# A change to a kernel

A Trainium2 kernel in Tile. Each change is traced through the code before it is run; then its result is given, and at the end why.

## The inputs

From the reference program:

~~~python
D_MODEL = 1024
BATCH = 1
SEQ = 512
DEPTH = 2
N_MIXERS = 2
N_SSD = (DEPTH + 1) // 2
N_GMLP = DEPTH // 2
SSD_EXPAND = 2
SSD_INNER = SSD_EXPAND * D_MODEL
SSD_HEADDIM = 64
SSD_HEADS = SSD_INNER // SSD_HEADDIM
SSD_GROUPS = 8
SSD_STATE = 128
SSD_CONV_DIM = SSD_INNER + 2 * SSD_GROUPS * SSD_STATE
SSD_IN_DIM = 2 * SSD_INNER + 2 * SSD_GROUPS * SSD_STATE + SSD_HEADS
CONV_K = 4
CHUNK = 128
DT_MIN = 0.001
DT_MAX = 0.1
GMLP_INNER = 2 * D_MODEL
GMLP_GROUPS = 16
GMLP_GROUP_DIM = GMLP_INNER // GMLP_GROUPS
GMLP_CHUNK = 128
FFN_DIM = int(math.ceil((8 * D_MODEL / 3) / 256) * 256)
PLE_DIM = 256
RMS_EPS = 1e-6
LN_EPS = 1e-5
kernel_name = 'hybrid_ssd_gmlp_trunk'
_first_inputs = setup_inputs
_narrow_inputs = setup_inputs
~~~

The reference program's inputs, by name, type and shape:

~~~text
x: float32 [1, 512, 1024]
p: float32 [2, 1, 512, 256]
norm_mix: float32 [2, 1024]
norm_ffn: float32 [2, 1024]
ssd_w_in: float32 [1, 1024, 6176]
ssd_conv_w: float32 [1, 4, 4096]
ssd_conv_b: float32 [1, 4096]
ssd_dt_bias: float32 [1, 32]
ssd_a_log: float32 [1, 32]
ssd_d: float32 [1, 32]
ssd_norm_w: float32 [1, 2048]
ssd_w_out: float32 [1, 2048, 1024]
gmlp_w_in: float32 [1, 1024, 4096]
gmlp_b_in: float32 [1, 4096]
gmlp_ln_w: float32 [1, 2048]
gmlp_ln_b: float32 [1, 2048]
gmlp_w_s: float32 [1, 16, 128, 128]
gmlp_b_s: float32 [1, 16, 128]
gmlp_w_out: float32 [1, 2048, 1024]
ffn_w_gate: float32 [2, 1024, 2816]
ffn_w_up: float32 [2, 1024, 2816]
ffn_w_down: float32 [2, 2816, 1024]
ple_w_proj: float32 [2, 256, 1024]
ple_norm: float32 [2, 1024]
ple_gate_norm: float32 [2, 1024]
ple_w_gate: float32 [2, 1024, 1024]
final_norm: float32 [1024]
~~~

## The kernel

This version passes the check below.

~~~python
from contextlib import ExitStack
import concourse.bass as bass
import concourse.tile as tile
from concourse import mybir
from concourse.masks import make_identity
from concourse._compat import with_exitstack
F32 = mybir.dt.float32
F32R = mybir.dt.float32r
AF = mybir.ActivationFunctionType
ALU = mybir.AluOpType
P = 128
S = 512
DM = 1024
KD = DM // P
FF = 2816
NCH = 4
SI = 2048
RMS_EPS = 1e-6
LN_EPS = 1e-5
PRI = 400
def f32(ap):
    return ap.bitcast(F32)
class Weights:
    def __init__(self, tc, raw_pool, hl_pool, ahead=2):
        self.tc, self.nc, self.raw_pool, self.hl_pool, self.ahead = tc, tc.nc, raw_pool, hl_pool, ahead
        self.raws, self.units = [], []
        self.loaded = self.split = self.taken = 0
        self.tiles = {}
    def add(self, dmas, views):
        r = len(self.raws)
        self.raws.append([dmas, None])
        for v in views:
            self.units.append((r, v))
    def _load(self, r):
        while self.loaded <= min(r, len(self.raws) - 1):
            raw = self.raw_pool.tile([P, 2048], F32, tag="wraw", name=f"wraw{self.loaded}")
            for dst, src in self.raws[self.loaded][0]:
                self.nc.sync.dma_start(out=dst(raw), in_=src)
            self.raws[self.loaded][1] = raw
            self.loaded += 1
    def _split(self, i):
        nc = self.nc
        while self.split <= min(i, len(self.units) - 1):
            n = self.split
            r, view = self.units[n]
            self._load(r + 1)
            src = view(self.raws[r][1])
            a, b = src.shape[1], src.shape[2]
            hi = self.hl_pool.tile([P, 1024], F32R, tag="whi", name=f"whi{n}")
            lo = self.hl_pool.tile([P, 1024], F32R, tag="wlo", name=f"wlo{n}")
            hi = hi[:, : a * b].rearrange("p (a b) -> p a b", b=b)
            lo = lo[:, : a * b].rearrange("p (a b) -> p a b", b=b)
            nc.scalar.activation(hi, src, AF.Copy)
            (nc.vector if n > 1 else nc.gpsimd).tensor_tensor(lo, src, f32(hi), op=ALU.subtract)
            self.tiles[n] = (hi, lo)
            self.split += 1
    def get(self, n=1, ahead=None):
        i = self.taken
        with self.tc.high_priority(offset=min(PRI, 50 * i)):
            self._split(i + max(n, self.ahead) if ahead is None else i + n - 1 + ahead)
        self.taken += n
        return [self.tiles.pop(i + j) for j in range(n)]
@with_exitstack
def trunk(ctx: ExitStack, tc: tile.TileContext, x, p, norm_mix, norm_ffn, ssd_w_in, ssd_conv_w,
          ssd_conv_b, ssd_dt_bias, ssd_a_log, ssd_d, ssd_norm_w, ssd_w_out, gmlp_w_in, gmlp_b_in,
          gmlp_ln_w, gmlp_ln_b, gmlp_w_s, gmlp_b_s, gmlp_w_out, ffn_w_gate, ffn_w_up, ffn_w_down,
          ple_w_proj, ple_norm, ple_gate_norm, ple_w_gate, final_norm, out):
    nc = tc.nc
    act = nc.scalar.activation
    tt = nc.vector.tensor_tensor
    stt = nc.vector.scalar_tensor_tensor
    mm = nc.tensor.matmul
    cp = ctx.enter_context(tc.tile_pool(name="cp", bufs=1))
    hp = ctx.enter_context(tc.tile_pool(name="hp", bufs=1))
    raw_pool = ctx.enter_context(tc.tile_pool(name="wr", bufs=2))
    hl_pool = ctx.enter_context(tc.tile_pool(name="wh", bufs=3))
    wk = ctx.enter_context(tc.tile_pool(name="wk", bufs=1))
    psp = ctx.enter_context(tc.tile_pool(name="psp", bufs=8, space=bass.MemoryType.PSUM))
    names = iter(range(10**6))
    BUFS = {"zs": 4, "acc": 2, "xsT": 4, "BT": 1, "CT": 2, "Btok": 1, "xdt": 2, "xdd": 1,
            "prev": 1, "x3": 1, "csb": 2, "lm": 2, "cbm": 1, "eb": 2, "u": 2, "sq": 2, "rs": 2}
    def work(tag, dt=F32):
        return wk.tile([P, S], dt, tag=tag, name=f"{tag}_{next(names)}", bufs=BUFS[tag])
    def slot(tag, dt=F32):
        return hp.tile([P, S], dt, tag=tag, name=f"{tag}_{next(names)}")
    sets = ["x", "g"]
    def xslot(k):
        return slot(f"{sets[0]}h{k}", F32R), slot(f"{sets[0]}l{k}", F32R)
    def gslot(k):
        return slot(f"{sets[1]}h{k}", F32R), slot(f"{sets[1]}l{k}", F32R)
    def bank():
        return psp.tile([P, S], F32, tag="ps", name=f"ps_{next(names)}")
    W = Weights(tc, raw_pool, hl_pool)
    def add_cols(src, col, kb, cols, units=None):
        v = src.rearrange("(k p) n -> p k n", p=P)
        W.add([(lambda t, kb=kb, cols=cols: t[:, : kb * cols].rearrange("p (k n) -> p k n", n=cols),
                v[:, :, col : col + cols])],
              [lambda t, kb=kb, cols=cols, m=m: t[:, : kb * cols].rearrange("p (k n) -> p k n", n=cols)
               [:, :, m * P : (m + 1) * P] for m in range(cols // P)])
    def add_proj(i):
        v = ple_w_proj[i].rearrange("(k p) n -> p k n", p=P)
        W.add([(lambda t: t.rearrange("p (k n) -> p k n", n=DM), v)],
              [lambda t, m=m: t.rearrange("p (k n) -> p k n", n=DM)[:, :, m * S : (m + 1) * S] for m in range(2)])
    def add_rows(src, row, kb):
        v = src[row * P : (row + kb) * P].rearrange("(k p) n -> p k n", p=P)
        W.add([(lambda t: t.rearrange("p (k n) -> p k n", n=DM), v)],
              [lambda t, m=m: t.rearrange("p (k n) -> p k n", n=DM)[:, :, m * S : (m + 1) * S] for m in range(2)])
    def add_halves(src, col, n):
        for j in range(n):
            for h2 in range(2):
                v = src[h2 * S : (h2 + 1) * S, col + j * S : col + (j + 1) * S]
                W.add([(lambda t: t.rearrange("p (k n) -> p k n", n=S), v.rearrange("(k p) n -> p k n", p=P))],
                      [lambda t, m=m: t.rearrange("p (k n) -> p k n", n=S)[:, 2 * m : 2 * m + 2] for m in range(2)])
    w_in0 = ssd_w_in[0]
    w_in0v = w_in0.rearrange("(k p) n -> p k n", p=P)
    def add_ffn(i):
        for part in FFN_PARTS:
            for j in range(part[0], part[1], 2):
                if i and j == 8:
                    add_proj(1)
                add_cols(ffn_w_gate[i], j * P, KD, 256)
                add_cols(ffn_w_up[i], j * P, KD, 256)
            kb = part[1] - part[0]
            for m in range(4):
                add_cols(ffn_w_down[i][part[0] * P : part[1] * P], m * 256, kb, 256)
    FFN_PARTS = ((0, 8), (8, 16), (16, 22))
    def add_dt():
        v128 = lambda t: t[:, :1024].rearrange("p (k n) -> p k n", n=P)
        W.add([(lambda t: v128(t)[:, :, :32], w_in0v[:, :, 6144:6176]),
               (lambda t: v128(t)[:, :, 32:], w_in0v[:, :, 6048:6144])], [v128])
    def add_group(g):
        W.add([(lambda t: t.rearrange("p (k n) -> p k n", n=256)[:, :, :P], w_in0v[:, :, 4096 + g * P : 4096 + (g + 1) * P]),
               (lambda t: t.rearrange("p (k n) -> p k n", n=256)[:, :, P:], w_in0v[:, :, 5120 + g * P : 5120 + (g + 1) * P])],
              [lambda t, m=m: t.rearrange("p (k n) -> p k n", n=256)[:, :, m * P : (m + 1) * P] for m in range(2)])
        if g == 5:
            for m in range(4):
                add_cols(ssd_w_out[0][0:1024], m * 256, 8, 256)
        if g == 0:
            add_dt()
        add_cols(w_in0, 2048 + g * 256, KD, 256)
        add_cols(w_in0, g * 256, KD, 256)
    for g in range(8):
        add_group(g)
    for m in range(4):
        add_cols(ssd_w_out[0][1024:1792], m * 256, 6, 256)
    add_proj(0)
    add_rows(ssd_w_out[0], 14, 2)
    add_ffn(0)
    for m in range(4):
        add_cols(ple_w_gate[0], m * 256, KD, 256)
    add_halves(gmlp_w_in[0], 2048, 4)
    for half in range(2):
        for j in range(4):
            add_cols(gmlp_w_in[0], half * 1024 + j * 256, KD, 256)
        for m in range(4):
            add_cols(gmlp_w_out[0][half * 1024 : (half + 1) * 1024], m * 256, 8, 256)
    add_ffn(1)
    add_halves(ple_w_gate[1], 0, 2)
    ident = cp.tile([P, P], F32, name="ident")
    make_identity(nc, ident)
    ones = cp.tile([P, P], F32, name="ones")
    nc.vector.memset(ones, 1.0)
    ones_r = cp.tile([P, P], F32R, name="ones_r")
    nc.vector.tensor_copy(ones_r, ones)
    U = cp.tile([P, P], F32, name="U")
    nc.gpsimd.memset(U, 1.0)
    nc.gpsimd.affine_select(out=U, in_=U, pattern=[[1, P]], compare_op=ALU.is_ge, fill=0.0, base=0, channel_multiplier=-1)
    Lm = work("x3")[:, :P]
    nc.gpsimd.memset(Lm, 1.0)
    nc.gpsimd.affine_select(out=Lm, in_=Lm, pattern=[[-1, P]], compare_op=ALU.is_gt, fill=0.0, base=0, channel_multiplier=1)
    eps6 = cp.tile([P, 1], F32, name="eps6")
    nc.vector.memset(eps6, RMS_EPS)
    eps5 = cp.tile([P, 1], F32, name="eps5")
    nc.vector.memset(eps5, LN_EPS)
    rowN, rowA, rowB, rowC = work("csb")[:, :P], work("Btok")[:, :P], work("cbm")[:, :P], work("prev")[:, :P]
    nc.scalar.dma_start(out=rowN[:16], in_=norm_mix.rearrange("i (b q) -> (i b) q", q=P))
    x_tok = []
    for c in range(NCH):
        a, b = slot(f"gh{2 * c}"), slot(f"gh{2 * c + 1}")
        nc.sync.dma_start(out=a, in_=x[0, c * P : (c + 1) * P, :S])
        nc.sync.dma_start(out=b, in_=x[0, c * P : (c + 1) * P, S:])
        x_tok.append((a, b))
    W._load(0)
    q = nc.sync
    q.dma_start(out=rowA, in_=ssd_conv_w[0].rearrange("j (b q) -> (j b) q", q=P))
    nc.vector.memset(rowB[:32], 0.0)
    for dst, src in (((16, 32), norm_ffn.rearrange("i (b q) -> (i b) q", q=P)),
                     ((32, 64), ssd_conv_b[0].rearrange("(b q) -> b q", q=P)),
                     ((64, 80), ssd_norm_w[0].rearrange("(b q) -> b q", q=P)),
                     ((80, 96), ple_norm.rearrange("i (b q) -> (i b) q", q=P)),
                     ((112, 128), ple_gate_norm.rearrange("i (b q) -> (i b) q", q=P))):
        q.dma_start(out=rowB[dst[0] : dst[1]], in_=src)
    d2 = cp.tile([P, 2], F32, name="d2")
    q.dma_start(out=d2[96:112], in_=ssd_d[0].rearrange("(b h) -> b h", h=2))
    nc.vector.tensor_copy(rowB[96:112].rearrange("b (h e) -> b h e", e=64),
                          d2[96:112].unsqueeze(2).to_broadcast([16, 2, 64]))
    dtb = cp.tile([P, 32], F32, name="dtb")
    q.dma_start(out=dtb, in_=ssd_dt_bias.partition_broadcast(P).rearrange("q o h -> q (o h)"))
    for dst, src in (((0, 8), final_norm.rearrange("(b q) -> b q", q=P)),
                     ((8, 24), gmlp_b_in[0, 0:2048].rearrange("(b q) -> b q", q=P)),
                     ((24, 40), gmlp_ln_w[0].rearrange("(b q) -> b q", q=P)),
                     ((40, 56), gmlp_ln_b[0].rearrange("(b q) -> b q", q=P))):
        q.dma_start(out=rowC[dst[0] : dst[1]], in_=src)
    p_tok = [None, None]
    def load_p(i, t):
        for j in range(2):
            nc.gpsimd.dma_start(
                out=t[j].rearrange("q (c d) -> q c d", d=256),
                in_=p[i, 0, j * 256 : (j + 1) * 256].rearrange("(c q) d -> q c d", q=P))
        p_tok[i] = t
    def tr(ps, src):
        nc.tensor.transpose(ps, src, ident)
    pcols = cp.tile([P, 4, P], F32, name="pcols")
    def mm3(ps, wh, wl, xh, xl, start, stop):
        mm(ps, wh, xh, start=start, stop=False)
        mm(ps, wh, xl, start=False, stop=False)
        mm(ps, wl, xh, start=False, stop=stop)
    def split(src, hi, lo):
        act(hi, src, AF.Copy)
        tt(lo, src, f32(hi), op=ALU.subtract)
    def stat(accum, eps, tag="BT"):
        hi, lo = work(tag, F32R), work("rs", F32R)
        split(accum, hi, lo)
        ps = bank()
        mm(ps, ones_r, lo, start=True, stop=False)
        mm(ps, ones_r, hi, start=False, stop=True)
        rs = work("rs")
        act(rs, ps, AF.Sqrt, bias=eps)
        nc.vector.reciprocal(rs, rs)
        return rs
    def rstd_tok(accum, eps=eps6):
        t = wk.tile([P, NCH, 2], F32, tag="rt", name=f"rt_{next(names)}", bufs=4)
        ps = bank()
        for c in range(NCH):
            mm(ps[:, 2 * c : 2 * c + 2], accum[:, c * P : (c + 1) * P], ones[:, :2], start=True, stop=True)
        flat = t.rearrange("q c o -> q (c o)")
        act(flat, ps[:, : 2 * NCH], AF.Sqrt, bias=eps)
        nc.vector.reciprocal(flat, flat)
        return t
    def on_rows(t, copy=nc.scalar.copy):
        ps = bank()
        for c in range(NCH):
            tr(ps[:, c * P : (c + 1) * P], t[:, c, 0:1].to_broadcast([P, P]))
        rs = work("rs")
        copy(rs, ps)
        return rs
    def embed_p(i, spare):
        for kb in range(2):
            ps = bank()
            for c in range(NCH):
                tr(ps[:, c * P : (c + 1) * P], p_tok[i][c // 2][:, (c % 2) * 256 + kb * P : (c % 2) * 256 + (kb + 1) * P])
            t = work("acc")
            nc.vector.tensor_copy(t, ps)
            split(t, *spare[kb])
    def ple_embed(i, spare):
        (ph, pl) = zip(*spare)
        E, accum = [], None
        for m2 in range(2):
            (wh, wl), = W.get()
            for mi in range(4):
                m = m2 * 4 + mi
                ps = bank()
                for k in range(2):
                    mm3(ps, wh[:, k, mi * P : (mi + 1) * P], wl[:, k, mi * P : (mi + 1) * P], ph[k], pl[k], k == 0, k == 1)
                e = slot(f"e{m}")
                nc.vector.tensor_scalar_mul(e, ps, pcol(80 + i * 8 + m))
                if accum is None:
                    accum = work("eb")
                    act(accum, ps, AF.Square, scale=1.0 / 32)
                else:
                    sq = work("sq")
                    act(sq, ps, AF.Square, scale=1.0 / 32)
                    nc.gpsimd.tensor_tensor(accum, accum, sq, op=ALU.add)
                E.append(e)
        def finish():
            rs = stat(accum, eps6)
            for m in range(8):
                nc.gpsimd.tensor_tensor(E[m], E[m], rs, op=ALU.mult)
            yield
        return E, finish()
    def sq_accum(src, accum, k, scale=1.0 / 32):
        sq = work("sq")
        act(sq, src, AF.Square, scale=scale)
        if accum is None:
            return sq
        nc.gpsimd.tensor_tensor(sq, sq, accum, op=ALU.add)
        return sq
    def pcol(n):
        return pcols[:, 1, n : n + 1]
    def pcolC(n):
        return pcols[:, 2, n : n + 1]
    def pcolN(n):
        return pcols[:, 3, n : n + 1]
    def to_columns(j, rows, n):
        ps = bank()
        nc.tensor.transpose(ps[:, :n], rows[:n], ident[:n, :n])
        nc.vector.tensor_copy(pcols[:, j, :n], ps[:, :n])
    H = [None] * KD
    Xh, Xl = [None] * KD, [None] * KD
    ss = cp.tile([P, NCH], F32, name="ss")
    ss2 = cp.tile([P, NCH, 2], F32, name="ss2")
    rtok = cp.tile([P, NCH, 1], F32, name="rtok")
    to_columns(3, rowN, 16)
    xT = [bank() for _ in range(KD - 1)]
    def tr_x(ps, k, c):
        tr(ps[:, c * P : (c + 1) * P], x_tok[c][k // 4][:, (k % 4) * P : (k % 4 + 1) * P])
    for c in range(NCH):
        one = slice(c, c + 1)
        stt(slot("e6"), x_tok[c][0], 1.0 / DM, x_tok[c][0], op0=ALU.mult, op1=ALU.mult, accum_out=ss2[:, c, 0:1])
        act(slot("e7"), x_tok[c][1], AF.Square, scale=1.0 / 32, accum_out=ss2[:, c, 1:2])
        tt(ss[:, one], ss2[:, c, 0:1], ss2[:, c, 1:2], op=ALU.add)
        act(rtok[:, c], ss[:, one], AF.Sqrt, bias=eps6)
        nc.vector.reciprocal(rtok[:, c], rtok[:, c])
        for k in range(KD - 1):
            tr_x(xT[k], k, c)
    rs = on_rows(rtok, nc.vector.tensor_copy)
    for k in range(KD):
        if k == KD - 1:
            xT.append(bank())
            for c in range(NCH):
                tr_x(xT[k], k, c)
        t = work("acc")
        stt(t, xT[k], pcolN(k), rs, op0=ALU.mult, op1=ALU.mult)
        Xh[k], Xl[k] = xslot(k)
        act(Xh[k], t, AF.Copy)
        (nc.gpsimd if k % 2 else nc.vector).tensor_tensor(Xl[k], t, f32(Xh[k]), op=ALU.subtract)
        H[k] = slot(f"h{k}")
        act(H[k], xT[k], AF.Copy)
    class Norm:
        def __init__(self, col, swap=False):
            self.col, self.accum, self.tok, self.rs = col, None, None, None
            if swap:
                nonlocal Xh, Xl
                Xh, Xl = [None] * KD, [None] * KD
                sets.reverse()
        def block(self, k):
            w = self.col(k)
            Xh[k], Xl[k] = xslot(k)
            act(Xh[k], H[k], AF.Identity, scale=w)
            stt(Xl[k], H[k], w, f32(Xh[k]), op0=ALU.mult, op1=ALU.subtract)
            self.accum = sq_accum(H[k], self.accum, k)
        def rstd(self):
            if self.rs is None:
                self.rs = stat(self.accum, eps6)
            return self.rs
    def gemm(n, KB, hi, lo, evac, outer=0, tick=None, ahead=None):
        m = 0
        while m < n:
            cnt = outer if m == 0 and outer > 1 else 1
            us = W.get(cnt, ahead)
            pss = [bank() for _ in range(cnt)]
            for k in range(KB):
                if tick is not None and k % (KB // 2 // cnt) == 0:
                    tick()
                for (wh, wl), ps in zip(us, pss):
                    mm3(ps, wh[:, k], wl[:, k], hi[k], lo[k], k == 0, k == KB - 1)
            for ps in pss:
                evac(m, ps)
                m += 1
    def conv_silu(b, ps, dst):
        a = work("acc")
        act(a, ps, AF.Identity, scale=pcols[:, 0, 96 + b : 97 + b], bias=pcol(32 + b))
        for j in (2, 1, 0):
            d = 3 - j
            stt(a[:, d:], ps[:, : S - d], pcols[:, 0, j * 32 + b : j * 32 + b + 1], a[:, d:], op0=ALU.mult, op1=ALU.add)
        act(dst, a, AF.Silu)
    GH, GL = [None] * KD, [None] * KD
    grp = {}
    def in_proj(g):
        d = {"xs": [], "zs": []}
        grp[g] = d
        def bc(m, ps):
            t = work("CT" if m else "BT")
            conv_silu((24 if m else 16) + g, ps, t)
            d["C" if m else "B"] = t
        def xs(m, ps):
            t = work("xsT")
            conv_silu(2 * g + m, ps, t)
            d["xs"].append(t)
        def z(m, ps):
            t = work("zs")
            act(t, ps, AF.Silu)
            d["zs"].append(t)
        return bc, xs, z
    def hb(t, g, c0, c1):
        return t[:, c0:c1, 4 * g : 4 * g + 4].unsqueeze(3).to_broadcast([P, c1 - c0, 4, 64])
    def v3(t):
        return t.rearrange("q (h e) -> q h e", e=64)
    def v4(t):
        return t.rearrange("q (c h e) -> q c h e", h=4, e=64)
    def hc(t, g, c, n=64):
        return t[:, c, 4 * g : 4 * g + 4].unsqueeze(2).to_broadcast([P, 4, n])
    def ssd(g):
        d = grp.pop(g)
        BT, CT, xsT, zs = d["B"], d["C"], d["xs"], d["zs"]
        sl = [slice(c * P, (c + 1) * P) for c in range(NCH)]
        segs, csbs = {}, {}
        def load(c):
            csbs[c] = work("csb")
            nc.gpsimd.dma_start(out=csbs[c].rearrange("q (h l) -> q h l", l=P),
                                in_=cs_dram[c, 4 * g : 4 * g + 4].partition_broadcast(P))
        def seg(c):
            csb = csbs.pop(c)
            for hh in range(4):
                o = csb[:, hh * P : (hh + 1) * P]
                nc.vector.tensor_scalar(o, o, cs[:, c, 4 * g + hh : 4 * g + hh + 1], 0.0, op0=ALU.subtract, op1=ALU.min)
            lm = work("lm")
            act(lm, csb, AF.Exp)
            l3 = lm.rearrange("q (h l) -> q h l", l=P)
            tt(l3, l3, cbm[:, sl[c]].unsqueeze(1).to_broadcast([P, 4, P]), op=ALU.mult)
            segs[c] = lm
        def load_eb(c2):
            t = work("eb").rearrange("q (b c l) -> q b c l", b=2, l=P)
            for h2 in range(2):
                for c in range(2 * c2, 2 * c2 + 2):
                    if c:
                        nc.gpsimd.dma_start(
                            out=t[h2 * 64 : (h2 + 1) * 64, :, c % 2],
                            in_=cs_dram[c, 4 * g : 4 * g + 4].rearrange("(b h) l -> h b l", h=2)[h2].partition_broadcast(64))
            ebs.append(t)
        def exp_eb(c2):
            t = ebs[c2] if c2 else ebs[0][:, :, 1]
            act(t, t, AF.Exp)
        def y(c):
            c2, cc = c // 2, c % 2
            if cc == 0:
                psd.append(bank())
                pso.append(bank())
            lm = segs.pop(c)
            for b in range(2):
                o = slice(b * 256 + cc * P, b * 256 + (cc + 1) * P)
                for h2 in range(2):
                    hh = 2 * b + h2
                    mm(psd[c2][h2 * 64 : (h2 + 1) * 64, o], xdt[c2][:, cc * 256 + hh * 64 : cc * 256 + (hh + 1) * 64],
                       lm[:, hh * P : (hh + 1) * P], start=True, stop=True)
                if c:
                    mm(pso[c2][:, o], prev[c - 1][:, b * P : (b + 1) * P], CT[:, sl[c]], start=True, stop=True)
        us, ebs, psd, pso = [], [], [], []
        def tail(c2):
            cols = slice(c2 * 256, (c2 + 1) * 256)
            d4, o4 = (t[c2].rearrange("q (b c l) -> q b c l", b=2, l=P) for t in (psd, pso))
            c = 0 if c2 else 1
            e = ebs[c2]
            if c2 == 0:
                nc.vector.tensor_copy(e[:, :, 0], d4[:, :, 0])
            tt(e[:, :, c:], o4[:, :, c:], e[:, :, c:], op=ALU.mult)
            tt(e[:, :, c:], d4[:, :, c:], e[:, :, c:], op=ALU.add)
            for b in range(2):
                if c2 == 0:
                    us.append(work("u"))
                o = us[b][:, cols]
                stt(o, xsT[b][:, cols], pcol(96 + 2 * g + b), e[:, b].rearrange("q c l -> q (c l)"), op0=ALU.mult, op1=ALU.add)
                tt(o, o, zs[b][:, cols], op=ALU.mult)
        load(0)
        load(1)
        yield 2
        ps = bank()
        for c in range(NCH):
            mm(ps[:, sl[c]], BT[:, sl[c]], CT[:, sl[c]], start=True, stop=True)
        cbm = work("cbm")
        tt(cbm.rearrange("q (c l) -> q c l", l=P), ps.rearrange("q (c l) -> q c l", l=P),
           U.unsqueeze(1).to_broadcast([P, NCH, P]), op=ALU.mult)
        ps = bank()
        for c in range(NCH):
            tr(ps[:, sl[c]], BT[:, sl[c]])
        Btok = work("Btok")
        act(Btok, ps, AF.Copy)
        xdt = []
        for c2 in range(2):
            ps = bank()
            for cc in range(2):
                for b in range(2):
                    tr(ps[:, cc * 256 + b * P : cc * 256 + (b + 1) * P], xsT[b][:, sl[2 * c2 + cc]])
            t = work("xdt")
            tt(v4(t), v4(ps), hb(dt, g, 2 * c2, 2 * c2 + 2), op=ALU.mult)
            xdt.append(t)
        x01, p01, x3 = work("xdd"), work("prev"), work("x3")
        nc.gpsimd.tensor_tensor(v4(x01), v4(xdt[0]), hb(dec, g, 0, 2), op=ALU.mult)
        nc.gpsimd.tensor_tensor(v3(x3[:, :256]), v3(xdt[1][:, :256]), hc(dec, g, 2), op=ALU.mult)
        xdd = [x01[:, :256], x01[:, 256:], x3[:, :256]]
        prev = [p01[:, :256], p01[:, 256:], x3[:, 256:]]
        seg(0)
        load(2)
        seg(1)
        load(3)
        load_eb(0)
        yield 3
        pst = [bank(), bank()]
        for c in range(3):
            mm(pst[c // 2][:, (c % 2) * 256 : (c % 2 + 1) * 256], Btok[:, sl[c]], xdd[c], start=True, stop=True)
        nc.vector.tensor_copy(prev[0], pst[0][:, :256])
        for c in (1, 2):
            nc.gpsimd.tensor_tensor(v3(prev[c]), v3(prev[c - 1]), hc(cd, g, c), op=ALU.mult)
            tt(prev[c], prev[c], pst[c // 2][:, (c % 2) * 256 : (c % 2 + 1) * 256], op=ALU.add)
        exp_eb(0)
        yield 1
        y(0)
        seg(2)
        load_eb(1)
        yield 2
        y(1)
        seg(3)
        exp_eb(1)
        tail(0)
        yield 2
        y(2)
        yield 2
        y(3)
        tail(1)
        accum = sq_accum(us[1], sq_accum(us[0], None, 0, scale=1.0 / 16), 1, scale=1.0 / 16)
        yield 4
        rs = stat(accum, eps5, "sq")
        for b in range(2):
            k = 2 * (g % 4) + b
            GH[k], GL[k] = gslot(k)
            stt(us[b], us[b], pcol(64 + 2 * g + b), rs, op0=ALU.mult, op1=ALU.mult)
            split(us[b], GH[k], GL[k])
    def add_h(m, ps):
        tt(H[m], H[m], ps, op=ALU.add)
    bc, xs, z = in_proj(0)
    def first_bc(m, ps):
        if m == 0:
            to_columns(0, rowA, P)
            to_columns(1, rowB, P)
            to_columns(2, rowC, 56)
        bc(m, ps)
    gemm(2, KD, Xh, Xl, first_bc, outer=2, ahead=0)
    alog = work("Btok")[:, :32]
    q.dma_start(out=alog, in_=ssd_a_log.partition_broadcast(P).rearrange("q o h -> q (o h)"))
    dtT = work("lm")
    gemm(1, KD, Xh, Xl, lambda m, ps: nc.vector.tensor_copy(dtT[:32], ps[:32]))
    gemm(1, KD, Xh, Xl, xs)
    ps_dt = bank()
    for c in range(NCH):
        nc.tensor.transpose(ps_dt[:, c * 32 : (c + 1) * 32], dtT[:32, c * P : (c + 1) * P], ident[:32, :32])
    def ct(name):
        return cp.tile([P, NCH, 32], F32, name=name)
    tmp = work("xdd").rearrange("q (n c h) -> q n c h", c=NCH, h=32)
    v, e_, s_, s2 = (tmp[:, n] for n in range(4))
    dt, da = ct("dt"), ct("da")
    tt(v, ps_dt[:, :P].rearrange("q (c h) -> q c h", h=32), dtb.unsqueeze(1).to_broadcast([P, NCH, 32]), op=ALU.add)
    act(s_, v, AF.Abs)
    act(e_, s_, AF.Exp, scale=-1.0)
    nc.vector.tensor_scalar_add(s_, e_, 2.0)
    nc.vector.reciprocal(s_, s_)
    tt(s_, s_, e_, op=ALU.mult)
    tt(s2, s_, s_, op=ALU.mult)
    nc.vector.tensor_scalar_mul(dt, s2, 2.0 / 17)
    for n in (15, 13, 11, 9, 7, 5, 3, 1):
        stt(dt, dt, 2.0 / n, s_ if n == 1 else s2, op0=ALU.add, op1=ALU.mult)
    stt(dt, v, 0.0, dt, op0=ALU.max, op1=ALU.add)
    act(alog, alog, AF.Exp)
    stt(da, dt, -1.0, alog.unsqueeze(1).to_broadcast([P, NCH, 32]), op0=ALU.mult, op1=ALU.mult)
    cs, dec, cd = ct("cs"), ct("dec"), ct("cd")
    cs_dram = ctx.enter_context(tc.tile_pool(name="dr", bufs=1, space=bass.MemoryType.DRAM)).tile([NCH, 32, P], F32, name="cs_dram")
    def decays():
        ps = bank()
        flat = [t.rearrange("q c h -> q (c h)") for t in (da, cs, dec, cd)]
        for j, mat in enumerate((U, Lm, ones)):
            mm(ps[:, j * P : (j + 1) * P], mat, flat[0], start=True, stop=True)
        nc.vector.tensor_copy(flat[1], ps[:, :P])
        for j in (1, 2):
            act(flat[1 + j], ps[:, j * P : (j + 1) * P], AF.Exp)
    def spread():
        ps = bank()
        for c in range(NCH):
            nc.tensor.transpose(ps[:32, c * P : (c + 1) * P], cs[:, c], ident)
        csT = work("lm")
        nc.vector.tensor_copy(csT[:32], ps[:32])
        nc.sync.dma_start(out=cs_dram.rearrange("c h l -> h c l"), in_=csT[:32].rearrange("h (c l) -> h c l", l=P))
    load_p(0, [slot("e6"), slot("e7")])
    gemm(1, KD, Xh, Xl, lambda m, ps: xs(1, ps))
    gemm(1, KD, Xh, Xl, lambda m, ps: z(0, ps))
    later = [lambda: None, decays]
    gemm(1, KD, Xh, Xl, lambda m, ps: z(1, ps), tick=lambda: later.pop(0)())
    running = []
    def tick():
        for r in list(running):
            r[0] -= 1
            if r[0] == 0:
                r[0] = next(r[1], None)
                if r[0] is None:
                    running.remove(r)
    begin = {0: 15, 1: 13, 7: 7}
    now = [0]
    def tock():
        for g in list(grp):
            if 12 * g + begin.get(g, 9) == now[0]:
                running.append([1, ssd(g)])
        now[0] += 1
        tick()
    now[0] = 12
    for g in range(1, 8):
        bc, xs, z = in_proj(g)
        for b, evac in enumerate((bc, bc, xs, xs, z, z)):
            gemm(1, KD, Xh, Xl, lambda m, ps: evac(b % 2, ps), tick=tock)
            if g == 1 and b == 0:
                spread()
            if g == 5 and b == 1:
                gemm(8, 8, GH, GL, add_h)
    spare = [xslot(k) for k in range(2)]
    embed_p(0, spare)
    gemm(8, 6, GH, GL, add_h, outer=2, tick=tick)
    while running:
        tick()
    E, finish_e = ple_embed(0, spare)
    assert not running
    nf = Norm(lambda k: pcol(16 + k))
    for m2 in range(2):
        (wh, wl), = W.get()
        pss = [bank() for _ in range(4)]
        for mi, ps in enumerate(pss):
            sl = slice(mi * P, (mi + 1) * P)
            for k in range(2):
                mm3(ps, wh[:, k, sl], wl[:, k, sl], GH[6 + k], GL[6 + k], k == 0, k == 1)
        for mi, ps in enumerate(pss):
            add_h(4 * m2 + mi, ps)
            nf.block(4 * m2 + mi)
    def ffn(norm, after, early):
        for pi, (b0, b1) in enumerate(FFN_PARTS):
            for j in range(b0, b1, 2):
                if norm.rs is not None:
                    next(early, None)
                gate = [None, None]
                def on_gate(m, ps):
                    rs = norm.rstd()
                    a = work("acc")
                    tt(a, ps, rs, op=ALU.mult)
                    s = work("zs")
                    act(s, a, AF.Silu)
                    nc.gpsimd.tensor_tensor(s, s, rs, op=ALU.mult)
                    gate[m] = s
                def on_up(m, ps):
                    k = j - b0 + m
                    t = work("xsT")
                    tt(t, ps, gate[m], op=ALU.mult)
                    GH[k], GL[k] = gslot(k)
                    split(t, GH[k], GL[k])
                gemm(2, KD, Xh, Xl, on_gate, outer=2 if j == 0 else 0)
                gemm(2, KD, Xh, Xl, on_up)
            def on_down(m, ps, last=pi == 2):
                add_h(m, ps)
                if last:
                    after(m)
            gemm(8, b1 - b0, GH, GL, on_down, outer=2)
    def ple_gate(norm, xh, xl, E, after):
        def on(m, ps):
            a = work("acc")
            tt(a, ps, norm.rstd(), op=ALU.mult)
            s = work("zs")
            act(s, a, AF.Sigmoid)
            nc.gpsimd.tensor_tensor(s, s, E[m], op=ALU.mult)
            tt(H[m], H[m], s, op=ALU.add)
            after(m)
        gemm(8, KD, xh, xl, on, outer=2)
    npg = Norm(lambda k: pcol(112 + k))
    ws_raw = [work("xdt"), work("xdt"), work("xdd"), work("x3")]
    bsb = [work("prev"), work("CT"), work("lm"), work("lm")]
    wsT = [work("csb"), work("csb"), work("cbm"), work("Btok")]
    binb = []
    for j in range(4):
        nc.gpsimd.dma_start(out=ws_raw[j].rearrange("t (g s) -> t g s", s=P), in_=gmlp_w_s[0, 4 * j : 4 * j + 4].rearrange("g t s -> t g s"))
        nc.gpsimd.dma_start(out=bsb[j].rearrange("q (g t) -> q g t", t=P),
                            in_=gmlp_b_s[0, 4 * j : 4 * j + 4].partition_broadcast(P))
    def spatial():
        next(finish_e)
        yield
        for j in range(4):
            ps = bank()
            for gg in range(4):
                tr(ps[:, gg * P : (gg + 1) * P], ws_raw[j][:, gg * P : (gg + 1) * P])
            tt(wsT[j].rearrange("s (g t) -> s g t", t=P), ps.rearrange("s (g t) -> s g t", t=P),
               U.unsqueeze(1).to_broadcast([P, 4, P]), op=ALU.mult)
        yield
        for j in range(4):
            ps = bank()
            mm(ps, ones, wsT[j], start=True, stop=True)
            for gg in range(4):
                sl = slice(gg * P, (gg + 1) * P)
                stt(bsb[j][:, sl], ps[:, sl], pcolC(40 + 4 * j + gg), bsb[j][:, sl], op0=ALU.mult, op1=ALU.add)
        for j, tag in enumerate(("xdt", "xdt", "xdd", "x3")):
            binb.append(work(tag))
            nc.gpsimd.dma_start(out=binb[j], in_=gmlp_b_in[0, 2048 + j * S : 2048 + (j + 1) * S].partition_broadcast(P))
        yield
    ffn(nf, npg.block, early=spatial())
    xh, xl = Xh, Xl
    nm1 = Norm(lambda k: pcolN(8 + k), swap=True)
    ple_gate(npg, xh, xl, E, nm1.block)
    V = [[None] * 4 for _ in range(NCH)]
    stats = cp.tile([P, NCH, 4, 6], F32, name="stats")
    mv = cp.tile([P, NCH, 2], F32, name="mv")
    for n in range(4):
        pss = [bank() for _ in range(NCH)]
        for kk in range(4):
            (wh, wl), = W.get()
            if n == 0 and kk == 3:
                nm1.tok = rstd_tok(nm1.accum)
            for k2 in range(2):
                k = 2 * kk + k2
                for c in range(NCH):
                    sl = slice(c * P, (c + 1) * P)
                    mm3(pss[c], Xh[k][:, sl], Xl[k][:, sl], wh[:, k2], wl[:, k2], k == 0, k == KD - 1)
        rs = nm1.rstd()
        for c in range(NCH):
            t = work("acc")
            stt(t, pss[c], nm1.tok[:, c, 0:1], binb[n], op0=ALU.mult, op1=ALU.add)
            V[c][n] = slot(f"e{4 * n + c}") if n < 2 else work("zs" if n == 2 else "xsT")
            act(V[c][n], t, AF.Gelu)
            nc.vector.bn_stats(stats[:, c, n], V[c][n])
    for c in range(NCH):
        nc.vector.bn_aggr(mv[:, c], stats[:, c].rearrange("q a b -> q (a b)"))
    sd = cp.tile([P, NCH], F32, name="sd")
    act(sd, mv[:, :, 1], AF.Sqrt, bias=eps5)
    nc.vector.reciprocal(sd, sd)
    for n in range(4):
        for c in range(NCH):
            nc.vector.tensor_scalar(V[c][n], V[c][n], mv[:, c, 0:1], sd[:, c : c + 1], op0=ALU.subtract, op1=ALU.mult)
    nf1 = Norm(lambda k: pcol(24 + k))
    for half in range(2):
        us = []
        def on_u(m, ps):
            a = work("acc")
            tt(a, ps, rs, op=ALU.mult)
            us.append(work("u"))
            act(us[-1], a, AF.Gelu, bias=pcolC(8 + half * 8 + m))
            if m:
                mix(m - 1)
        def mix(m):
            g = half * 8 + m
            j, gg = g // 4, g % 4
            uu = us[m]
            pm = bank()
            for c in range(NCH):
                mm(pm[:, c * P : (c + 1) * P], V[c][j][:, gg * P : (gg + 1) * P], wsT[j][:, gg * P : (gg + 1) * P], start=True, stop=True)
            mx = work("BT" if m % 2 else "CT")
            stt(mx.rearrange("d (c t) -> d c t", t=P), pm.rearrange("d (c t) -> d c t", t=P), pcolC(24 + g),
                bsb[j][:, gg * P : (gg + 1) * P].unsqueeze(1).to_broadcast([P, NCH, P]), op0=ALU.mult, op1=ALU.add)
            nc.gpsimd.tensor_tensor(mx, mx, uu, op=ALU.mult)
            GH[m], GL[m] = gslot(m)
            split(mx, GH[m], GL[m])
        gemm(8, KD, Xh, Xl, on_u)
        mix(7)
        def on_out(m, ps):
            add_h(m, ps)
            if half:
                nf1.block(m)
        gemm(8, 8, GH, GL, on_out, outer=2)
    we = [work("prev"), work("xdd")]
    wf = [work("csb"), work("csb")]
    for nt in range(2):
        nc.gpsimd.dma_start(out=we[nt], in_=ple_norm[1, nt * S : (nt + 1) * S].partition_broadcast(P))
        nc.gpsimd.dma_start(out=wf[nt], in_=final_norm[nt * S : (nt + 1) * S].partition_broadcast(P))
    E = [[slot(f"e{2 * c + nt}") for nt in range(2)] for c in range(NCH)]
    sums = cp.tile([P, 2, NCH, 3], F32, name="sums")
    rte = cp.tile([P, NCH], F32, name="rte")
    rtf = cp.tile([P, NCH], F32, name="rtf")
    def rms_tok(dst, n, c0=0, c1=NCH):
        tt(dst[:, c0:c1], sums[:, n, c0:c1, 0], sums[:, n, c0:c1, 1], op=ALU.add)
        act(dst[:, c0:c1], dst[:, c0:c1], AF.Sqrt, bias=eps6)
        nc.vector.reciprocal(dst[:, c0:c1], dst[:, c0:c1])
    def embed_tok():
        (ph, pl) = zip(*spare)
        for nt in range(2):
            (wh, wl), = W.get()
            for c in range(NCH):
                sl = slice(c * P, (c + 1) * P)
                ps = bank()
                for k in range(2):
                    mm3(ps, ph[k][:, sl], pl[k][:, sl], wh[:, k], wl[:, k], k == 0, k == 1)
                nc.vector.tensor_copy(E[c][nt], ps)
                act(work("sq"), ps, AF.Square, scale=1.0 / 32, accum_out=sums[:, 0, c, nt : nt + 1])
    def embed_finish():
        rms_tok(rte, 0)
        for c in range(NCH):
            for nt in range(2):
                stt(E[c][nt], E[c][nt], rte[:, c : c + 1], we[nt], op0=ALU.mult, op1=ALU.mult)
    npg1 = Norm(lambda k: pcol(120 + k))
    spare = [(work("lm", F32R), work("xdt", F32R)) for _ in range(2)]
    def embed():
        load_p(1, [work("cbm"), work("Btok")])
        yield
        embed_p(1, spare)
        yield
        yield
        embed_tok()
        yield
        embed_finish()
        yield
    ffn(nf1, npg1.block, embed())
    h_tok = [[slot(f"xh{2 * c + nt}") for nt in range(2)] for c in range(NCH)]
    def transpose_h(nt):
        for c in range(NCH):
            ps = bank()
            for kk in range(4):
                tr(ps[:, kk * P : (kk + 1) * P], H[4 * nt + kk][:, c * P : (c + 1) * P])
            act(h_tok[c][nt], ps, AF.Copy)
    def on_gate_tok(c, nt, ps, o, n, last):
        g = work("zs")[:, :n]
        act(g, ps[:, o : o + n], AF.Sigmoid, scale=rtok2[:, c, 0:1])
        if last:
            act(rte[:, :1], g[:, :1], AF.Sqrt)
        ge = work("xsT")[:, :n]
        h = h_tok[c][nt][:, o : o + n]
        tt(ge, g, E[c][nt][:, o : o + n], op=ALU.mult)
        tt(h, h, ge, op=ALU.add)
        dst = sums[:, 1, c, nt : nt + 1]
        if nt and (c == 2 or last):
            stt(work("sq")[:, :n], h, 1.0 / DM, h, op0=ALU.mult, op1=ALU.mult, accum_out=dst)
        else:
            act(work("sq")[:, :n], h, AF.Square, scale=1.0 / 32, accum_out=dst)
        nc.gpsimd.tensor_tensor(h, h, wf[nt][:, o : o + n], op=ALU.mult)
    def norm_out(c0, c1):
        rms_tok(rtf, 1, c0, c1)
        for c in range(c0, c1):
            for n in range(2):
                o = slot(f"xl{2 * c + n}")
                if n and c == 3:
                    act(o, h_tok[c][n], AF.Identity, scale=rtf[:, c : c + 1])
                else:
                    nc.vector.tensor_scalar_mul(o, h_tok[c][n], rtf[:, c : c + 1])
                nc.sync.dma_start(out=out[0, c * P : (c + 1) * P, n * S : (n + 1) * S], in_=o)
    for nt in range(2):
        parts = [(c, 0, S) for c in range(NCH)]
        if nt:
            parts[-1:] = [(NCH - 1, 0, 256), (NCH - 1, 256, 256)]
        pss = [bank() for _ in parts]
        def products(i, kk, wh, wl):
            c, o, n = parts[i]
            sl, cols = slice(c * P, (c + 1) * P), slice(o, o + n)
            for k2 in range(2):
                k = 2 * kk + k2
                mm3(pss[i][:, cols], Xh[k][:, sl], Xl[k][:, sl], wh[:, k2, cols], wl[:, k2, cols], k == 0, k == KD - 1)
        first = 1 if nt else 4
        for kk in range(first):
            (wh, wl), = W.get()
            for i in range(len(parts)):
                products(i, kk, wh, wl)
        if nt == 0:
            rtok2 = rstd_tok(npg1.accum)
            transpose_h(0)
            transpose_h(1)
        us = W.get(4 - first) if nt else []
        for i, (c, o, n) in enumerate(parts):
            for kk, (wh, wl) in enumerate(us, first):
                products(i, kk, wh, wl)
            on_gate_tok(c, nt, pss[i], o, n, o > 0)
            if nt and c == 1:
                norm_out(0, 2)
            if nt and c == 3 and o == 0:
                s3 = sums[:, 1, 3]
                tt(s3[:, 0:1], s3[:, 0:1], s3[:, 1:2], op=ALU.add)
    norm_out(2, 3)
    norm_out(3, 4)
_INS = ['x', 'p', 'norm_mix', 'norm_ffn', 'ssd_w_in', 'ssd_conv_w', 'ssd_conv_b', 'ssd_dt_bias',
        'ssd_a_log', 'ssd_d', 'ssd_norm_w', 'ssd_w_out', 'gmlp_w_in', 'gmlp_b_in', 'gmlp_ln_w',
        'gmlp_ln_b', 'gmlp_w_s', 'gmlp_b_s', 'gmlp_w_out', 'ffn_w_gate', 'ffn_w_up', 'ffn_w_down',
        'ple_w_proj', 'ple_norm', 'ple_gate_norm', 'ple_w_gate', 'final_norm']
_OUTS = [((1, 512, 1024), 'float32')]
def kernel(**inputs):
    import numpy as _np
    import concourse.bacc as _bacc
    import concourse.tile as _tile
    from concourse import mybir as _mybir
    from concourse.bass_utils import run_bass_kernel_spmd as _run
    nc = _bacc.Bacc("TRN2", target_bir_lowering=False, num_devices=1)
    arrays, args = {}, []
    for name in _INS:
        a = _np.ascontiguousarray(inputs[name])
        arrays[f"in_{name}_dram"] = a
        args.append(nc.dram_tensor(f"in_{name}_dram", a.shape, _mybir.dt.from_np(a.dtype), kind="ExternalInput").ap())
    for i, (shape, dtype) in enumerate(_OUTS):
        dt = _mybir.dt.from_np(_np.dtype(dtype))
        args.append(nc.dram_tensor(f"out_{i}_dram", shape, dt, kind="ExternalOutput").ap())
    with _tile.TileContext(nc) as tc:
        trunk(tc, *args)
    r = _run(nc, [arrays], core_ids=[0])
    got = tuple(r.results[0][f"out_{i}_dram"] for i in range(len(_OUTS)))
    return got[0]
~~~

## The check

Each version is built for the chip and then run in the instruction-level simulator with its race detector on. The run must end, and the outputs must be finite and agree with the reference within bounds. A version can fail by a data race, a semaphore race, a deadlock, NaN or inf, wrong values, a read of memory that it has not written, or a refusal by the build. The simulator fills memory that was never written with NaN and refuses most reads of bytes that still belong to an earlier tile. Tile gives a tile its slot at its first write; tiles of one tag take their slots in the order in which the code first writes them, while other ready work may be reordered; a deadlock over slots is found when the kernel is built.

## Change 1, to the kernel above

~~~diff
--- before.py
+++ after.py
@@ -78,7 +78,7 @@
     psp = ctx.enter_context(tc.tile_pool(name="psp", bufs=8, space=bass.MemoryType.PSUM))
     names = iter(range(10**6))
     BUFS = {"zs": 4, "acc": 2, "xsT": 4, "BT": 1, "CT": 2, "Btok": 1, "xdt": 2, "xdd": 1,
-            "prev": 1, "x3": 1, "csb": 2, "lm": 2, "cbm": 1, "eb": 2, "u": 2, "sq": 2, "rs": 2}
+            "prev": 1, "x3": 1, "csb": 4, "cbm": 1, "u": 2, "sq": 2, "rs": 2}
     def work(tag, dt=F32):
         return wk.tile([P, S], dt, tag=tag, name=f"{tag}_{next(names)}", bufs=BUFS[tag])
     def slot(tag, dt=F32):
@@ -265,7 +265,7 @@
                 e = slot(f"e{m}")
                 nc.vector.tensor_scalar_mul(e, ps, pcol(80 + i * 8 + m))
                 if accum is None:
-                    accum = work("eb")
+                    accum = work("rs")
                     act(accum, ps, AF.Square, scale=1.0 / 32)
                 else:
                     sq = work("sq")
@@ -394,66 +394,48 @@
         d = grp.pop(g)
         BT, CT, xsT, zs = d["B"], d["C"], d["xs"], d["zs"]
         sl = [slice(c * P, (c + 1) * P) for c in range(NCH)]
-        segs, csbs = {}, {}
+        lm, cte = [], [None]
         def load(c):
-            csbs[c] = work("csb")
-            nc.gpsimd.dma_start(out=csbs[c].rearrange("q (h l) -> q h l", l=P),
-                                in_=cs_dram[c, 4 * g : 4 * g + 4].partition_broadcast(P))
+            lm.append(work("csb"))
+            nc.gpsimd.dma_start(out=lm[c].rearrange("q (h l) -> q h l", l=P),
+                                in_=cs_dram[0, c, 4 * g : 4 * g + 4].partition_broadcast(P))
+            if c:
+                cte.append(slot(f"e{c}"))
+                nc.gpsimd.dma_start(out=cte[c].rearrange("q (h l) -> q h l", l=P),
+                                    in_=cs_dram[1, c, 4 * g : 4 * g + 4].partition_broadcast(P))
         def seg(c):
-            csb = csbs.pop(c)
             for hh in range(4):
-                o = csb[:, hh * P : (hh + 1) * P]
+                o = lm[c][:, hh * P : (hh + 1) * P]
                 nc.vector.tensor_scalar(o, o, cs[:, c, 4 * g + hh : 4 * g + hh + 1], 0.0, op0=ALU.subtract, op1=ALU.min)
-            lm = work("lm")
-            act(lm, csb, AF.Exp)
-            l3 = lm.rearrange("q (h l) -> q h l", l=P)
-            tt(l3, l3, cbm[:, sl[c]].unsqueeze(1).to_broadcast([P, 4, P]), op=ALU.mult)
-            segs[c] = lm
-        def load_eb(c2):
-            t = work("eb").rearrange("q (b c l) -> q b c l", b=2, l=P)
-            for h2 in range(2):
-                for c in range(2 * c2, 2 * c2 + 2):
-                    if c:
-                        nc.gpsimd.dma_start(
-                            out=t[h2 * 64 : (h2 + 1) * 64, :, c % 2],
-                            in_=cs_dram[c, 4 * g : 4 * g + 4].rearrange("(b h) l -> h b l", h=2)[h2].partition_broadcast(64))
-            ebs.append(t)
-        def exp_eb(c2):
-            t = ebs[c2] if c2 else ebs[0][:, :, 1]
-            act(t, t, AF.Exp)
+            act(lm[c], lm[c], AF.Exp)
+        def heads(t):
+            return t.rearrange("q (h l) -> q h l", l=P)
         def y(c):
             c2, cc = c // 2, c % 2
             if cc == 0:
-                psd.append(bank())
-                pso.append(bank())
-            lm = segs.pop(c)
+                psy.append(bank())
             for b in range(2):
                 o = slice(b * 256 + cc * P, b * 256 + (cc + 1) * P)
                 for h2 in range(2):
                     hh = 2 * b + h2
-                    mm(psd[c2][h2 * 64 : (h2 + 1) * 64, o], xdt[c2][:, cc * 256 + hh * 64 : cc * 256 + (hh + 1) * 64],
-                       lm[:, hh * P : (hh + 1) * P], start=True, stop=True)
-                if c:
-                    mm(pso[c2][:, o], prev[c - 1][:, b * P : (b + 1) * P], CT[:, sl[c]], start=True, stop=True)
-        us, ebs, psd, pso = [], [], [], []
+                    half, l, f = slice(h2 * 64, (h2 + 1) * 64), slice(hh * P, (hh + 1) * P), slice(hh * 64, (hh + 1) * 64)
+                    mm(psy[c2][half, o], xdt[c2][:, cc * 256 :][:, f], lm[c][:, l], start=True, stop=c == 0)
+                    if c:
+                        mm(psy[c2][half, o], prev[c - 1][:, f], cte[c][:, l], start=False, stop=True)
+        us, psy = [], []
         def tail(c2):
             cols = slice(c2 * 256, (c2 + 1) * 256)
-            d4, o4 = (t[c2].rearrange("q (b c l) -> q b c l", b=2, l=P) for t in (psd, pso))
-            c = 0 if c2 else 1
-            e = ebs[c2]
-            if c2 == 0:
-                nc.vector.tensor_copy(e[:, :, 0], d4[:, :, 0])
-            tt(e[:, :, c:], o4[:, :, c:], e[:, :, c:], op=ALU.mult)
-            tt(e[:, :, c:], d4[:, :, c:], e[:, :, c:], op=ALU.add)
             for b in range(2):
                 if c2 == 0:
                     us.append(work("u"))
                 o = us[b][:, cols]
-                stt(o, xsT[b][:, cols], pcol(96 + 2 * g + b), e[:, b].rearrange("q c l -> q (c l)"), op0=ALU.mult, op1=ALU.add)
+                stt(o, xsT[b][:, cols], pcol(96 + 2 * g + b), psy[c2][:, b * 256 : (b + 1) * 256], op0=ALU.mult, op1=ALU.add)
                 tt(o, o, zs[b][:, cols], op=ALU.mult)
-        load(0)
-        load(1)
+        for c in range(NCH):
+            load(c)
         yield 2
+        for c in range(NCH):
+            seg(c)
         ps = bank()
         for c in range(NCH):
             mm(ps[:, sl[c]], BT[:, sl[c]], CT[:, sl[c]], start=True, stop=True)
@@ -479,11 +461,10 @@
         nc.gpsimd.tensor_tensor(v3(x3[:, :256]), v3(xdt[1][:, :256]), hc(dec, g, 2), op=ALU.mult)
         xdd = [x01[:, :256], x01[:, 256:], x3[:, :256]]
         prev = [p01[:, :256], p01[:, 256:], x3[:, 256:]]
-        seg(0)
-        load(2)
-        seg(1)
-        load(3)
-        load_eb(0)
+        for c in range(NCH):
+            tt(heads(lm[c]), heads(lm[c]), cbm[:, sl[c]].unsqueeze(1).to_broadcast([P, 4, P]), op=ALU.mult)
+            if c:
+                nc.gpsimd.tensor_tensor(heads(cte[c]), heads(cte[c]), CT[:, sl[c]].unsqueeze(1).to_broadcast([P, 4, P]), op=ALU.mult)
         yield 3
         pst = [bank(), bank()]
         for c in range(3):
@@ -492,23 +473,16 @@
         for c in (1, 2):
             nc.gpsimd.tensor_tensor(v3(prev[c]), v3(prev[c - 1]), hc(cd, g, c), op=ALU.mult)
             tt(prev[c], prev[c], pst[c // 2][:, (c % 2) * 256 : (c % 2 + 1) * 256], op=ALU.add)
-        exp_eb(0)
-        yield 1
+        yield 2
         y(0)
-        seg(2)
-        load_eb(1)
-        yield 2
         y(1)
-        seg(3)
-        exp_eb(1)
         tail(0)
         yield 2
         y(2)
-        yield 2
         y(3)
         tail(1)
         accum = sq_accum(us[1], sq_accum(us[0], None, 0, scale=1.0 / 16), 1, scale=1.0 / 16)
-        yield 4
+        yield 5
         rs = stat(accum, eps5, "sq")
         for b in range(2):
             k = 2 * (g % 4) + b
@@ -527,7 +501,7 @@
     gemm(2, KD, Xh, Xl, first_bc, outer=2, ahead=0)
     alog = work("Btok")[:, :32]
     q.dma_start(out=alog, in_=ssd_a_log.partition_broadcast(P).rearrange("q o h -> q (o h)"))
-    dtT = work("lm")
+    dtT = work("csb")
     gemm(1, KD, Xh, Xl, lambda m, ps: nc.vector.tensor_copy(dtT[:32], ps[:32]))
     gemm(1, KD, Xh, Xl, xs)
     ps_dt = bank()
@@ -551,23 +525,24 @@
     stt(dt, v, 0.0, dt, op0=ALU.max, op1=ALU.add)
     act(alog, alog, AF.Exp)
     stt(da, dt, -1.0, alog.unsqueeze(1).to_broadcast([P, NCH, 32]), op0=ALU.mult, op1=ALU.mult)
-    cs, dec, cd = ct("cs"), ct("dec"), ct("cd")
-    cs_dram = ctx.enter_context(tc.tile_pool(name="dr", bufs=1, space=bass.MemoryType.DRAM)).tile([NCH, 32, P], F32, name="cs_dram")
+    cs, ecs, dec, cd = ct("cs"), ct("ecs"), ct("dec"), ct("cd")
+    cs_dram = ctx.enter_context(tc.tile_pool(name="dr", bufs=1, space=bass.MemoryType.DRAM)).tile([2, NCH, 32, P], F32, name="cs_dram")
     def decays():
         ps = bank()
-        flat = [t.rearrange("q c h -> q (c h)") for t in (da, cs, dec, cd)]
+        flat = [t.rearrange("q c h -> q (c h)") for t in (da, cs, ecs, dec, cd)]
         for j, mat in enumerate((U, Lm, ones)):
             mm(ps[:, j * P : (j + 1) * P], mat, flat[0], start=True, stop=True)
         nc.vector.tensor_copy(flat[1], ps[:, :P])
-        for j in (1, 2):
-            act(flat[1 + j], ps[:, j * P : (j + 1) * P], AF.Exp)
+        for j in range(3):
+            act(flat[2 + j], ps[:, j * P : (j + 1) * P], AF.Exp)
     def spread():
-        ps = bank()
-        for c in range(NCH):
-            nc.tensor.transpose(ps[:32, c * P : (c + 1) * P], cs[:, c], ident)
-        csT = work("lm")
-        nc.vector.tensor_copy(csT[:32], ps[:32])
-        nc.sync.dma_start(out=cs_dram.rearrange("c h l -> h c l"), in_=csT[:32].rearrange("h (c l) -> h c l", l=P))
+        for j, t in enumerate((cs, ecs)):
+            ps = bank()
+            for c in range(NCH):
+                nc.tensor.transpose(ps[:32, c * P : (c + 1) * P], t[:, c], ident)
+            csT = work("csb")
+            nc.vector.tensor_copy(csT[:32], ps[:32])
+            nc.sync.dma_start(out=cs_dram[j].rearrange("c h l -> h c l"), in_=csT[:32].rearrange("h (c l) -> h c l", l=P))
     load_p(0, [slot("e6"), slot("e7")])
     gemm(1, KD, Xh, Xl, lambda m, ps: xs(1, ps))
     gemm(1, KD, Xh, Xl, lambda m, ps: z(0, ps))
@@ -655,7 +630,7 @@
         gemm(8, KD, xh, xl, on, outer=2)
     npg = Norm(lambda k: pcol(112 + k))
     ws_raw = [work("xdt"), work("xdt"), work("xdd"), work("x3")]
-    bsb = [work("prev"), work("CT"), work("lm"), work("lm")]
+    bsb = [work("prev"), work("CT"), work("csb"), work("csb")]
     wsT = [work("csb"), work("csb"), work("cbm"), work("Btok")]
     binb = []
     for j in range(4):
@@ -775,7 +750,7 @@
             for nt in range(2):
                 stt(E[c][nt], E[c][nt], rte[:, c : c + 1], we[nt], op0=ALU.mult, op1=ALU.mult)
     npg1 = Norm(lambda k: pcol(120 + k))
-    spare = [(work("lm", F32R), work("xdt", F32R)) for _ in range(2)]
+    spare = [(work("csb", F32R), work("xdt", F32R)) for _ in range(2)]
     def embed():
         load_p(1, [work("cbm"), work("Btok")])
         yield
~~~

### Trace

1. The hunks in order.
 - `BUFS`: `csb` goes from 2 to 4; `lm` (2) and `eb` (2) go; `rs` stays 2.
 - `ple_embed`: the running sum of squares moves from `work("eb")` to `work("rs")`.
 - `ssd`, loads and `seg`: `lm[c]` now lives in `csb`, `exp` runs in place, and `cte[c]` for c = 1..3 takes slots `e1`..`e3` (one buffer each) from `cs_dram[1]`.
 - `y`/`tail`: one bank `psy[c2]` replaces `psd` and `pso`; a second matmul per head adds with `start=False`.
 - `ssd`, body: the mask and the `CT` multiply move, and the yields change.
 - `dtT`, `bsb[2:4]`, `spare`: from `lm` to `csb`.
 - `decays`/`spread`: `ecs` is new, and `cs_dram` becomes `[2, NCH, 32, P]`.

2. Tags and space. Does any `work("lm")` or `work("eb")` remain? The five uses of `lm` (`seg`, `dtT`, `csT`, `bsb`, `spare`) are all replaced, and the two of `eb` (`load_eb`, `ple_embed`) too, so no lookup fails. Space: minus 4 tiles plus 2 tiles of 2 KiB per partition, plus `ecs` at 512 B. It shrinks.

3. PSUM in `y`. For c = 1, b = 0, h2 = 0: `mm(psy[c2][half, o], ..., start=True, stop=c == 0)` clears the bits of the whole bank on partitions 0-63 and sets those of `o`; then `start=False` adds on the same `o`. Could a later `start=True` spoil an open group? h2 = 1 is on partitions 64-127, other quadrants. b = 1 clears the bits on quadrants 0-1 again, but only after b = 0's pair is closed; the Trainium skill's PSUM page says bits are cleared, not data. y(1) after y(0) keeps y(0)'s columns likewise. For c = 0 only one matmul runs, with `stop=True`. Closed by the consecutive issue of each pair and in-order matmuls.

4. Arithmetic. `prev[c - 1][:, f]` is [128 states, 64], and `cte[c][:, l]` is `CT` times exp(cs) for head hh. The product is [64, 128], which equals the old `o4 * e` because exp(cs) depends only on head and position. `decays` writes `flat[2]` = `ecs` from the `U` product, `flat[3]` = `dec` from `Lm`, and `flat[4]` = `cd` from `ones`: indices j = 0, 1, 2 match. `spread` writes both halves of `cs_dram` before group 0 loads: `spread` comes after the g = 1, b = 0 gemm (`now` = 14), and group 0 starts at `now` = 15.

5. Legality. `nc.gpsimd.tensor_tensor(heads(cte[c]), ...)` has SBUF operands only. `stt(o, xsT..., pcol, psy...)` has a single PSUM tensor input. Matmul output starts are partitions 0 and 64. Nothing here is refused.

6. Timing of `ssd`. The yields are now 2, 3, 2, 2, 5 = 14 ticks, where they were 16. Group 3 starts at 45 and ends at 59, before the g = 5 output gemm at `now` = 64. Group 4 ends at 71, after that gemm is written. Group 7 starts at 91 and calls `tail(0)` at 98, after its z gemms. Group g+1 loads 12 ticks after group g (10 for group 1 after group 0), while y(3) is written 9 ticks in, so `csb` and `e1`..`e3` have their readers already written. Closed.

7. `csb` in the later phases. `bsb[2]`, `bsb[3]`, `wsT[0]` and `wsT[1]` fill four slots; `wf` and then `spare` follow. `wf` waits on readers in `mix`, which are written earlier. No cycle there.

8. `rs`, two slots. In `ple_embed`: `accum = work("rs")`, first written at m = 0, takes slot A. Its last read is in `finish()`, through `stat(accum, eps6)`. When is that called? `finish_e` is advanced only by `next(finish_e)` in `spatial`, which `ffn` advances at `if norm.rs is not None: next(early, None)`. At j = 0 `norm.rs` is None, so the call comes at j = 2.

9. Before that, at j = 0, `on_gate` calls `norm.rstd()`, which is `stat(nf.accum, eps6)`. `lo = work("rs")` takes slot B. `lo` is read by `mm(ps, ones_r, lo, ...)`, then released. `rs = work("rs")` is first written by `act(rs, ps, AF.Sqrt, bias=eps)`, after both matmuls, so it can take B. Slot A still belongs to the PLE sum. `nf.rs` is then read by `tt(a, ps, rs, op=ALU.mult)` in every gate block up to j = 20, so B is held through the whole FFN.

10. At j = 2, `finish` runs `stat(accum, eps6)`. `lo = work("rs")` needs a slot at `tt(lo, src, f32(hi), op=ALU.subtract)`. Can A be free? No: that same instruction reads `accum`, so `accum` is released only after `lo` has been written. Can B be free? Only after the last `on_gate` read of `nf.rs`, which the code writes later (j = 2 to 20).

11. Can the scheduler defer the `lo` write past all the gates and so escape? `finish`'s `ps = bank()` has tag `ps`, and its first write is `mm(ps, ones_r, lo, start=True, ...)`, which needs `lo`. The gate banks of j = 2 come after it in the code under the same tag, and tiles of one tag are first written in code order. So the gate matmuls of j = 2 cannot start until `finish`'s bank has been written. Even taken alone, waiting on A is self-blocking: the write of `lo` waits for a tile that this write must read.

12. The cycle: `lo` waits for the release of `nf.rs`; that release waits for the gate reads of j = 2 to 20; those wait for gate banks; those banks wait for `finish`'s bank; and that waits for `lo`. Before the change `accum` was in `eb`, so `nf.rs` held one `rs` slot and `lo` had the other, passing it on to the final `rs`. The cycle depends on no timing.

13. Other places. `stat(accum, eps5, "sq")` in `ssd` uses `rs` while no `ple_embed` sum exists: `while running: tick()` ends before `ple_embed` is called. The second layer uses `embed_tok`, which takes no `rs`.

14. Weighing. The PSUM accumulation, the decay tables and the retagged tiles hold up. The `rs` tag is asked for three simultaneously live tiles (the PLE sum, `nf.rs`, `lo`) with two slots, and the third can only be served by readers that sit behind it. The forecast is a deadlock over slots, found when the kernel is built.

Verdict before the run: it deadlocks (chance of passing: 4 in 100).

### Result

The version deadlocked.

~~~text
DeadlockException: Deadlock detected!
Tile xdd_631_4520 (needed by I-4521, InstDMACopy from kernel.py::658) is waiting for a slot of tag 'xdd' of pool 'wk' (bufs=1); all of that tag's slots are held by xdd_561_3996.
Tile prev_1051_8654 (needed by I-8658, InstDMACopy from kernel.py::726) is waiting for a slot of tag 'prev' of pool 'wk' (bufs=1); all of that tag's slots are held by prev_563_3998.
Tile xdt_629_4516 (needed by I-4517, InstDMACopy from kernel.py::658) is waiting for a slot of tag 'xdt' of pool 'wk' (bufs=2); all of that tag's slots are held by xdt_559_3994, xdt_560_3995.
Tile x3_632_4522 (needed by I-4523, InstDMACopy from kernel.py::658) is waiting for a slot of tag 'x3' of pool 'wk' (bufs=1); all of that tag's slots are held by x3_562_3997.
Tile rs_590_4167 (needed by I-4169, InstTensorTensor from kernel.py::220) is waiting for a slot of tag 'rs' of pool 'wk' (bufs=2); all of that tag's slots are held by rs_505_3775, rs_576_4077.
Tile wraw40_4254 (needed by I-4255, InstDMACopy from kernel.py::38) is waiting for a slot of tag 'wraw' of pool 'wr' (bufs=2); all of that tag's slots are held by wraw38_4094, wraw39_4184.
Tile whi76_4220 (needed by I-4222, InstActivation from kernel.py::53) is waiting for a slot of tag 'whi' of pool 'wh' (bufs=3); all of that tag's slots are held by whi73_4096, whi74_4131, whi75_4186.
If the tiles on a line above must be live at the same time, raise bufs= for their tag or give some of them another tag.
  line 849, in kernel: with _tile.TileContext(nc) as tc:
~~~

## Trying a fix

Steps 8 to 12 found it: `rs_590_4167`, wanted by the subtraction at line 220, is `lo` in `finish`; the holders `rs_505_3775` and `rs_576_4077` are the PLE sum and `nf.rs`. The sum needs a tag outside `rs`; `u` is idle there and costs no space.

~~~diff
--- before.py
+++ after.py
@@ -266,5 +266,5 @@
                 nc.vector.tensor_scalar_mul(e, ps, pcol(80 + i * 8 + m))
                 if accum is None:
-                    accum = work("rs")
+                    accum = work("u")
                     act(accum, ps, AF.Square, scale=1.0 / 32)
                 else:
~~~

With the sum in `u`, `nf.rs` holds one `rs` slot and `lo`, then the final `rs`, pass through the other. Group 7 has written its last reads of `us` before `ple_embed`, and `on_u` asks for `u` only after `finish`, so no cycle forms. The waits for `xdd`, `prev`, `xdt` and `x3` follow from the stalled `spatial`. Space does not grow. What remains is a hidden fault in the untested `csb` reuse or the PSUM accumulation. Chance of passing: 88 in 100.

The patched version passed the check.

The pass confirms that moving the PLE sum out of `rs` removes the deadlock, with `csb`, `cte` and `psy` kept; the patched version was not run on a chip. The patch cures the fault and gives up no part of the change. It gives up a possible overlap: the sum's first write now waits for a `u` slot that group 7 must release. `"rs": 3` in `BUFS` would be another place to mend, at 2 KiB per partition.

## Why change 1 failed

The deciding rule is stated in the check: tiles of one tag are first written in code order. The slot count is in `BUFS`. A tile that an instruction reads cannot free its slot for the tile which that same instruction writes. Before the change, the sum sat in `eb`, outside `rs`, so two `rs` slots were enough for the FFN's held result and one passing temporary.

On a chip. The build stops while the instructions are being ordered, so no program exists and nothing reaches a chip.

The trace in hindsight. Steps 8 to 12 decided it, and they hold.

Step 6 is false: "Group g+1 loads 12 ticks after group g (10 for group 1 after group 0)". Starts are 15, 25, 33, 45, 57, 69, 81, 91, so group 2 loads 8 ticks after group 1 and group 7 loads 10 after group 6. With `y(3)` 9 ticks in, group 2's `csb` and `e1` to `e3` loads are written at 33, before group 1's `y(2)` and `y(3)` at 34. Its loads for c = 2 and 3 wait for these reads; the patched version has the same schedule and passes, so this is no fault.

To carry over. When an accumulator moves to another tag, list every tile of that tag live between its first write and its last read, including the temporary that the last reader itself must write, and compare the largest number that must be live at one time with `bufs`.
